# A change to a kernel

A Trainium2 kernel in Tile for eight cores. Each change is traced through the code before it is run; then its result is given, and at the end why.

## The inputs

From the reference program:

~~~python
D_MODEL = 1024
BATCH = 1
SEQ = 512
DEPTH = 1
GRID_W = 64
CTX_LEN = 256
EPS = 1e-6
MLA_HEADS = 8
MLA_NOPE = 64
MLA_ROPE = 32
MLA_V_HEAD = 64
MLA_Q_LORA = 384
MLA_KV_LORA = 256
MLA_WIDTH = MLA_HEADS * MLA_V_HEAD
MLA_SCALE = (MLA_NOPE + MLA_ROPE) ** -0.5
ROPE_AXIS_DIM = MLA_ROPE // 2
ROPE_THETA = 10000.0
Q_BLOCK = 128
GLA_HEADS = 4
GLA_HEAD_K = 128
GLA_HEAD_V = 128
GLA_KEY = GLA_HEADS * GLA_HEAD_K
GLA_VALUE = GLA_HEADS * GLA_HEAD_V
GLA_QSCALE = GLA_HEAD_K ** -0.5
GATE_RANK = 16
GATE_NORM = 16.0
GLA_CHUNK = 64
D_FF = 2816
CONV_W = 3
IN_SPLITS = (MLA_Q_LORA, MLA_KV_LORA, MLA_ROPE, GLA_KEY, GLA_KEY, GLA_VALUE, GLA_VALUE, 2 * GATE_RANK, 2 * D_MODEL)
IN_COLS = sum(IN_SPLITS)
kernel_name = "hybrid_mla_gla_convglu_dit"
~~~

The reference program's inputs, by name, type and shape, before any split over the cores:

~~~text
x: bfloat16 [1, 512, 1024]
c: bfloat16 [1, 1024]
ctx: bfloat16 [1, 256, 1024]
c_ctx: bfloat16 [1024]
w_ada: bfloat16 [1, 1024, 6144]
b_ada: bfloat16 [1, 6144]
norm1_g: bfloat16 [1, 1024]
w_in: bfloat16 [1, 1024, 4800]
q_norm_g: bfloat16 [1, 384]
w_uq: bfloat16 [1, 384, 768]
kv_norm_g: bfloat16 [1, 256]
w_ukv: bfloat16 [1, 256, 1024]
gla_w_decay: bfloat16 [1, 2, 16, 512]
gla_b_decay: bfloat16 [1, 2, 512]
gla_norm_g: bfloat16 [1, 128]
w_br_mla: bfloat16 [1, 512, 1024]
w_br_gla: bfloat16 [1, 512, 1024]
w_out: bfloat16 [1, 1024, 1024]
norm2_g: bfloat16 [1, 1024]
w_up: bfloat16 [1, 1024, 5632]
conv_w: bfloat16 [1, 3, 3, 2816]
conv_b: bfloat16 [1, 2816]
w_down: bfloat16 [1, 2816, 1024]
final_g: bfloat16 [1024]
~~~

## The kernel

This version passes the check below.

~~~python
import numpy as np
import ml_dtypes
from concourse import mybir
import concourse.bass as bass
BF = mybir.dt.bfloat16
F32 = mybir.dt.float32
FR = mybir.dt.float32r
ACT = mybir.ActivationFunctionType
ALU = mybir.AluOpType
AX = mybir.AxisListType
G8 = [list(range(8))]
EPS = 1e-6
PERSIST = set(
    "mod1 hl hc kvg qg h2g0 h2g1 ident vrow xo wbm wbg wo cw cwT ones sc brow wa2 vec gr_ mlr gtr gtm wug wuv wd xT gfb warm_src dg gp ms2 mod2".split()
)
ALIAS = {"gm": "wlr", "dk": "xno", "eb": "hof", "sth": "wa1"}
def input_shard_spec():
    return {}
def _bf(a):
    return np.asarray(a, dtype=np.float32).astype(ml_dtypes.bfloat16)
def _consts():
    ident = np.eye(128, dtype=np.float32)
    blk = np.kron(np.eye(2), np.ones((64, 64)))
    per_dir = []
    s = np.arange(128)
    for d in range(2):
        lower = (s[:, None] <= s[None, :]) if d == 0 else (s[:, None] >= s[None, :])
        L = lower * blk
        U = blk - L
        swap = ident
        tot = np.zeros((128, 2))
        tot[:64, 0] = 1
        tot[64:, 1] = 1
        par = np.zeros((128, 2))
        par[:, d] = 1
        sel = np.zeros((128, 1))
        sel[16 * d:16 * d + 16] = 1
        sel[32] = 1
        per_dir.append(np.concatenate([L / 16, U / 16, L, swap, tot / 16, par, sel], axis=1))
    cdir = _bf(np.stack(per_dir))
    t = np.arange(512)
    row, col = (t // 64).astype(np.float64), (t % 64).astype(np.float64)
    inv = 10000.0 ** (-np.arange(0, 16, 2) / 16.0)
    ar, ac = row[:, None] * inv, col[:, None] * inv
    ang = np.concatenate([ar, ar, ac, ac], axis=1)
    tq = np.concatenate([np.cos(ang).T, np.sin(ang).T], axis=0)
    tk = np.zeros((8, 64, 96))
    for r in range(8):
        tk[r, :, :64] = tq[:, 64 * r:64 * r + 64]
        tk[r, :32, 64:] = 1.0
    return _bf(ident), cdir, tq.astype(np.float32), tk.astype(np.float32)
def kernel(tc, ins, outs):
    nc = tc.nc
    out = outs[0]
    V, S, P, T, SY = nc.vector, nc.scalar, nc.gpsimd, nc.tensor, nc.sync
    ident_np, cdir_np, tq_np, tk_np = _consts()
    ident_d = nc.inline_tensor(ident_np, name="c_ident")
    cdir_d = nc.inline_tensor(cdir_np, name="c_dir")
    tq_d = nc.inline_tensor(tq_np, name="c_tq")
    tk_d = nc.inline_tensor(tk_np, name="c_tk")
    ET = mybir.EngineType
    regs = [ET.SP, ET.Activation, ET.DVE]
    cvec_src = (ins["c"][0], ins["c_ctx"])
    pid = nc.partition_id(engines=regs)
    dr = nc.snap(pid % 2, engines=regs)
    gh = nc.snap(pid // 2, engines=[ET.SP, ET.Activation])
    x, ctx = ins["x"][0], ins["ctx"][0]
    w_in, w_ada = ins["w_in"][0], ins["w_ada"][0]
    from contextlib import ExitStack
    with ExitStack() as es:
        sb = es.enter_context(tc.sbuf_pool(name="sb", bufs=1))
        wk = es.enter_context(tc.sbuf_pool(name="wk", bufs=2))
        ps = es.enter_context(tc.psum_pool(name="ps", bufs=1))
        def mm(name, shape=(128, 512), dt=F32):
            return ps.tile(list(shape), dt, name=name, tag="mm", bufs=3)
        def one(name, shape=(128, 512), dt=F32):
            return ps.tile(list(shape), dt, name=name, tag="one", bufs=1)
        def wide(name, shape=(128, 1024), dt=F32):
            return ps.tile(list(shape), dt, name=name, tag="wide", bufs=2)
        es.enter_context(tc.manual_schedule(engines={ET.PE, ET.DVE, ET.Activation, ET.SP, ET.Pool}))
        early = tc.sbuf_pool(name="early", bufs=1)
        pools = {"cur": early.__enter__()}
        def T_(shape, name, dt=BF):
            keep = name in PERSIST or pools["cur"] is None
            return (sb if keep else pools["cur"]).tile(list(shape), dt, name=name, tag=ALIAS.get(name, name))
        SYNC = mybir.DependencyInfo(mybir.DependencyClass.Sync, mybir.DependencyReason.DATA)
        def after(inst, name):
            tc.add_manual_dep(inst.ins, name, SYNC, reason="queue order")
        chain = []
        def ld(dst, src, depth=0, eng=None):
            i = (eng or SY).dma_start(out=dst, in_=src)
            if depth:
                if len(chain) >= depth:
                    after(i, chain[-depth].ins.name)
                chain.append(i)
            return i
        wada_v = w_ada.rearrange("(p k) c -> p k c", k=8)
        win_v = w_in.rearrange("(k p) c -> p k c", p=128)
        cvec = T_([128, 2, 8], "cvec")
        ld(cvec[:, 0, :], ins["c"][0].rearrange("(p k) -> p k", k=8))
        ld(cvec[:, 1, :], ins["c_ctx"].rearrange("(p k) -> p k", k=8), eng=S)
        S.preload_act_table_set("natural_log_exp_and_others")
        wa1 = T_([128, 8, 256], "wa1")
        brow = T_([1, 768], "brow")
        xo = T_([96, 1024], "xo")
        ld(xo[0:64, :], x[bass.ds(pid * 64, 64), :])
        ld(xo[64:96, :], ctx[bass.ds(pid * 32, 32), :], eng=S)
        ld(wa1[:], wada_v[:, :, bass.ds(pid * 256, 256)])
        ld(brow[:, 0:256], ins["b_ada"][:, bass.ds(pid * 256, 256)], eng=S)
        ident = T_([128, 128], "ident")
        vrow1 = T_([8, 128], "vrow1")
        vrow = T_([22, 128], "vrow")
        def small_loads():
            P.dma_start(out=ident[:], in_=ident_d[:, :])
            P.dma_start(out=vrow1[:], in_=ins["norm1_g"][0].rearrange("(k p) -> k p", p=128))
            o = 0
            for nm, n in (("q_norm_g", 3), ("kv_norm_g", 2), ("norm2_g", 8), ("final_g", 8), ("gla_norm_g", 1)):
                a = ins[nm]
                a = a if len(a.shape) == 1 else a[0]
                P.dma_start(out=vrow[o:o + n, :], in_=a.rearrange("(k p) -> k p", p=128))
                vof[nm] = (o, n)
                o += n
        vof = {}
        wlr = T_([128, 8, 768], "wlr")
        DEP = 2
        ld(wlr[:, :, 384:640], win_v[:, :, 384:640], DEP)
        ld(wlr[:, :, 704:736], win_v[:, :, 640:672])
        ld(wlr[:, :, 640:672], win_v[:, :, 2720:2752])
        ones = T_([128, 128], "ones")
        V.memset(ones[:], 1.0)
        epst = sb.tile([128, 1], F32, name="epst")
        V.memset(epst[:], EPS)
        def rsqrt(dst, src, n=128):
            S.activation(dst, src, ACT.Ln, bias=epst[0:n, :])
            S.activation(dst, dst, ACT.Exp, scale=-0.5)
        e = T_([128, 16], "silu_e", F32)
        cv = cvec[:].rearrange("p c k -> p (c k)")
        V.tensor_scalar(e[:], cv, -80.0, None, ALU.max)
        S.activation(e[:], e[:], ACT.Exp, scale=-1.0)
        V.tensor_scalar(e[:], e[:], 1.0, None, ALU.add)
        V.reciprocal(e[:], e[:])
        sc = T_([128, 2, 8], "sc")
        V.tensor_tensor(sc[:].rearrange("p c k -> p (c k)"), cv, e[:], ALU.mult)
        def mod_part(name, w, nblk, boff):
            pm = mm(f"pm_{name}", (128, nblk, 2))
            for b in range(nblk):
                for k in range(8):
                    T.matmul(pm[:, b, :], w[:, k, b * 128:(b + 1) * 128], sc[:, :, k], start=(k == 0), stop=False)
                T.matmul(pm[:, b, :], brow[:, boff + b * 128:boff + (b + 1) * 128], ones[0:1, 0:2], start=False, stop=True)
            return pm
        col = {}
        def open_col(dsts):
            stack = ExitStack()
            cc = stack.enter_context(tc.collective(replica_groups=G8, shared_outs=dsts, sems=len(dsts)))
            col.update(cc=cc, sems=list(cc.sems), stack=stack)
        def send(dst, src, pattern, kind):
            rs = col["sems"].pop()
            inc = col["cc"].remote_dma_broadcast_einops(dst, src, remote_sem=rs, **{kind: pattern})
            return lambda: col["cc"].wait_inc(rs, inc, acquire=[dst])
        def bcast(dst, src, pattern, kind):
            send(dst, src, pattern, kind)()
        mod1 = T_([128, 8, 4], "mod1", F32)
        hl = T_([128, 8, 512], "hl")
        hc = T_([128, 8, 256], "hc")
        kvg = T_([128, 3, 8, 96], "kvg")
        qg = T_([128, 3, 8, 64], "qg")
        mod2 = T_([128, 8, 4], "mod2", F32)
        gr_ = T_([128, 8, 64], "gr_")
        gtr = T_([128, 8, 64], "gtr")
        gtm = T_([128, 8, 2, 64], "gtm")
        mlr = T_([128, 8, 64], "mlr")
        h2g = [T_([128, 8, 4, 64], f"h2g{h}") for h in range(2)]
        hlv = hl[:].rearrange("p k (r f) -> p k r f", f=64)
        hcv = hc[:].rearrange("p k (r f) -> p k r f", f=32)
        gtv = gtm[:].rearrange("p r g f -> p r (g f)")
        h2v = [t[:].rearrange("p r b f -> p r (b f)") for t in h2g]
        open_col([mod1[:], hlv, hcv, kvg[:], qg[:], gtr[:], gr_[:], mod2[:], mlr[:], gtv, h2v[0], h2v[1]])
        small_loads()
        P.memset(wlr[:, :, 672:704], 0.0)
        qs = T_([128, 3, 64], "qs")
        kvs = T_([128, 3, 96], "kvs")
        P.memset(kvs[:, 2, :], 0.0)
        glT = T_([33, 768], "glT")
        P.memset(glT[32:33, :], 1.0)
        ka = T_([128, 768], "ka", FR)
        qa = T_([128, 512], "qa", FR)
        nmx = T_([128, 4], "nmx")
        mrow = T_([1, 512], "mrow")
        v2 = T_([128, 2, 2, 128], "v2")
        P.memset(v2[:], 0.0)
        lnq = T_([128, 1], "lnq", F32)
        P.memset(lnq[:], float(np.log(128.0 ** -0.5)))
        warm_src = T_([128, 512], "warm_src")
        P.memset(warm_src[:], 0.0)
        def warm(n, name):
            p = mm(name)
            for _ in range(n):
                T.matmul(p[:], ones[:], warm_src[:], start=True, stop=True)
        junko = wk.tile([96, 1024], BF, name="junko", tag="junk", bufs=1)
        sso = T_([96, 2], "sso", F32)
        S.activation(junko[:], xo[:], ACT.Square, scale=1.0 / 32.0, accum_out=sso[:, 0:1])
        rsqrt(sso[:, 1:2], sso[:, 0:1], 96)
        identf = T_([128, 128], "identf", F32)
        V.tensor_copy(identf[:], ident[:])
        xno = T_([96, 1024], "xno", F32)
        V.tensor_scalar(xno[:], xo[:], sso[:, 1:2], None, ALU.mult)
        pm1 = mod_part("a", wa1, 2, 0)
        ms1 = T_([128, 4], "ms1", F32)
        i_ms1 = V.tensor_copy(ms1[:], pm1[:].rearrange("p b c -> p (b c)"))
        bcast(mod1[:], ms1[:], "R p f -> S p R f", "repeat")
        after(ld(wlr[:, :, 0:384], win_v[:, :, 0:384], DEP), i_ms1.ins.name)
        tk = T_([128, 96], "tk", F32)
        ld(tk[64:128, :], tk_d[bass.ds(pid, 1), :, :].rearrange("a p c -> (a p) c"))
        wkv = T_([128, 8, 256], "wkv")
        ld(wkv[:, :, 0:128], win_v[:, :, bass.ds(gh * 128 + 1184, 128)], DEP)
        pho = wide("pho", (128, 8, 128))
        for k in range(8):
            T.transpose(pho[:, k, 0:96], xno[:, k * 128:(k + 1) * 128], identf[0:96, 0:96])
        n1 = T_([128, 8], "n1", F32)
        pv1 = mm("pv1", (128, 8), BF)
        T.transpose(pv1[:], vrow1[:], ident[0:8, 0:8])
        V.tensor_copy(n1[:], pv1[:])
        m1v = mod1[:].rearrange("p r (b c) -> p (r b) c", c=2)
        g1 = T_([128, 2, 8], "g1", F32)
        sh1 = T_([128, 2, 8], "sh1", F32)
        for c in range(2):
            V.scalar_tensor_tensor(g1[:, c, :], m1v[:, 8:16, c], 1.0, n1[:], ALU.add, ALU.mult)
            V.tensor_copy(sh1[:, c, :], m1v[:, 0:8, c])
        hown = T_([128, 8, 96], "hown")
        hof = T_([128, 8, 96], "hof", F32)
        hlo = T_([128, 8, 96], "hlo")
        V.tensor_tensor(hof[:, :, 0:64], pho[:, :, 0:64], g1[:, 0, :].unsqueeze(2).to_broadcast([128, 8, 64]), ALU.mult)
        V.tensor_tensor(hof[:, :, 0:64], hof[:, :, 0:64], sh1[:, 0, :].unsqueeze(2).to_broadcast([128, 8, 64]), ALU.add)
        for k in range(4):
            S.activation(hof[:, k, 64:96], pho[:, k, 64:96], ACT.Identity, scale=g1[:, 1, k:k + 1], bias=sh1[:, 1, k:k + 1])
        i_hown = V.tensor_copy(hown[:, :, 0:64], hof[:, :, 0:64])
        V.tensor_tensor(hof[:, 4:8, 64:96], pho[:, 4:8, 64:96], g1[:, 1, 4:8].unsqueeze(2).to_broadcast([128, 4, 32]), ALU.mult)
        V.tensor_tensor(hof[:, 4:8, 64:96], hof[:, 4:8, 64:96], sh1[:, 1, 4:8].unsqueeze(2).to_broadcast([128, 4, 32]), ALU.add)
        S.copy(hown[:, :, 64:96], hof[:, :, 64:96])
        w_hl = send(hlv, hown[:, :, 0:64], "R p k f -> S p k R f", "repeat")
        w_hc = send(hcv, hown[:, :, 64:96], "R p k f -> S p k R f", "repeat")
        w_hl()
        w_hc()
        V.tensor_tensor(hlo[:], hof[:], hown[:], ALU.subtract)
        after(ld(wkv[:, :, 128:256], win_v[:, :, bass.ds(gh * 128 + 1696, 128)], DEP), i_hown.ins.name)
        wdr = T_([33, 128], "wdr")
        wdec = T_([33, 128], "wdec")
        ld(wdr[0:32, :], ins["gla_w_decay"][0].rearrange("a r c -> (a r) c")[:, bass.ds(gh * 128, 128)])
        ld(wdr[32:33, :], ins["gla_b_decay"][0][bass.ds(dr, 1), bass.ds(gh * 128, 128)])
        cdir = T_([128, 517], "cdir")
        ld(cdir[:], cdir_d[bass.ds(dr, 1), :, :].rearrange("a p c -> p (a c)"))
        Lc, Uc, Mk = (cdir[:, i * 128:(i + 1) * 128] for i in range(3))
        tot, par = cdir[:, 512:514], cdir[:, 514:516]
        wuq = T_([128, 3, 128], "wuq")
        ld(wuq[:, :, 0:96], ins["w_uq"][0].rearrange("(k p) c -> p k c", p=128)[:, :, bass.ds(pid * 96, 96)], DEP)
        wuk = T_([128, 2, 128], "wuk")
        ld(wuk[:], ins["w_ukv"][0].rearrange("(k p) c -> p k c", p=128)[:, :, bass.ds(pid * 128, 128)], DEP)
        tq = T_([128, 512], "tq", F32)
        ld(tq[64:128, :], tq_d[:, :])
        cw = T_([10, 352], "cw")
        ld(cw[0:9, :], ins["conv_w"][0].rearrange("a b c -> (a b) c")[:, bass.ds(pid * 352, 352)])
        ld(cw[9:10, :], ins["conv_b"][:, bass.ds(pid * 352, 352)])
        wq = T_([128, 8, 128], "wq")
        ld(wq[:], win_v[:, :, bass.ds(gh * 128 + 672, 128)], DEP)
        DEP = 3
        wgt = T_([128, 3, 8, 128], "wgt")
        for g, c0 in ((2, gh * 128 + 2208), (1, pid * 128 + 3776), (0, pid * 128 + 2752)):
            ld(wgt[:, g, :, :], win_v[:, :, bass.ds(c0, 128)], DEP)
        ld(brow[:, 256:768], ins["b_ada"][:, bass.ds(pid * 512 + 2048, 512)])
        wa2 = T_([128, 8, 512], "wa2")
        for q in range(2):
            ld(wa2[:, q * 4:q * 4 + 4, :], wada_v[:, q * 4:q * 4 + 4, bass.ds(pid * 512 + 2048, 512)], DEP)
        wbg = T_([128, 4, 1024], "wbg")
        wbm = T_([128, 4, 1024], "wbm")
        wo = T_([128, 8, 1024], "wo")
        for t, nm, nk in ((wbg, "w_br_gla", 4), (wbm, "w_br_mla", 4), (wo, "w_out", 8)):
            v = ins[nm][0].rearrange("(k p) c -> p k c", p=128)
            for q in range(0, nk, 2):
                ld(t[:, q:q + 2, :], v[:, q:q + 2, :], DEP)
        wup_v = ins["w_up"][0].rearrange("(k p) c -> p k c", p=128)
        wug = T_([128, 8, 352], "wug")
        wuv = T_([128, 8, 352], "wuv")
        for t, c0 in ((wug, 2816), (wuv, 0)):
            for q in range(2):
                ld(t[:, q * 4:q * 4 + 4, :], wup_v[:, q * 4:q * 4 + 4, bass.ds(pid * 352 + c0, 352)], DEP)
        wd = T_([128, 3, 1024], "wd")
        wdn = ins["w_down"][0]
        ld(wd[:, 0:2, :], wdn[bass.ds(pid * 352, 256), :].rearrange("(k p) c -> p k c", p=128), DEP)
        ld(wd[0:96, 2, :], wdn[bass.ds(pid * 352 + 256, 96), :], DEP)
        gfb = T_([128, 512], "gfb")
        for i in range(2):
            ld(gfb[i * 64:(i + 1) * 64, :], ins["final_g"][i * 512:(i + 1) * 512].partition_broadcast(64), DEP)
        pv = mm("pv", (128, 22), BF)
        T.transpose(pv[:], vrow[:], ident[0:22, 0:22])
        vec = T_([128, 22], "vec", F32)
        def vcol(nm):
            o, n = vof[nm]
            return vec[:, o:o + n]
        pxo = mm("pxo", (128, 512), BF)
        for k in range(8):
            T.transpose(pxo[:, k * 64:(k + 1) * 64], xo[0:64, k * 128:(k + 1) * 128], ident[0:64, 0:64])
        xT = T_([128, 512], "xT")
        S.copy(xT[:], pxo[:])
        warm(10, "warm_b")
        kr = wlr[:, :, 704:736].rearrange("p k (a h e) -> p k a h e", a=2, h=2)
        ro = wlr[:, :, 736:768].rearrange("p k (a h e) -> p k a h e", a=2, h=2)
        for a in range(2):
            V.tensor_scalar(ro[:, :, a, 0, :], kr[:, :, a, 1, :], -1.0, None, ALU.mult)
            V.tensor_copy(ro[:, :, a, 1, :], kr[:, :, a, 0, :])
        V.tensor_copy(vec[:], pv[:])
        plr = mm("plr", (128, 480))
        for b in (3, 4, 0, 1, 2, 5):
            n = 64 if b < 3 else 96
            of = b * 64 if b < 3 else 192 + (b - 3) * 96
            for k in range(8):
                T.matmul(plr[:, of:of + n], wlr[:, k, b * 128:(b + 1) * 128], hown[:, k, 0:n], start=(k == 0), stop=False)
                T.matmul(plr[:, of:of + n], wlr[:, k, b * 128:(b + 1) * 128], hlo[:, k, 0:n], start=False, stop=(k == 7))
        sq = T_([128, 384], "sq")
        S.activation(sq[:, 192:384], plr[:, 192:384], ACT.Square, scale=1.0 / 16.0)
        S.activation(sq[:, 0:192], plr[:, 0:192], ACT.Square, scale=384 ** -0.5)
        pss = mm("pss", (128, 160))
        for b in range(2):
            T.matmul(pss[:, 64:160], ones[:], sq[:, 192 + b * 96:288 + b * 96], start=(b == 0), stop=(b == 1))
        for b in range(3):
            T.matmul(pss[:, 0:64], ones[:], sq[:, b * 64:(b + 1) * 64], start=(b == 0), stop=(b == 2))
        rlr = T_([128, 160], "rlr", F32)
        rsqrt(rlr[:], pss[:])
        V.tensor_copy(kvs[0:32, 2, :], plr[0:32, 384:480])
        t1 = T_([128, 96], "t1", F32)
        t2 = T_([128, 96], "t2", F32)
        V.tensor_tensor(t1[64:96, :], plr[64:96, 384:480], tk[64:96, :], ALU.mult)
        V.tensor_tensor(t2[64:96, :], plr[96:128, 384:480], tk[96:128, :], ALU.mult)
        V.tensor_tensor(kvs[64:96, 2, :], t1[64:96, :], t2[64:96, :], ALU.add)
        V.tensor_tensor(kvs[96:128, 2, :], t1[64:96, :], t2[64:96, :], ALU.add)
        for b in range(2):
            V.scalar_tensor_tensor(kvs[:, b, :], plr[:, 192 + b * 96:288 + b * 96], vcol("kv_norm_g")[:, b:b + 1], rlr[:, 64:160], ALU.mult, ALU.mult)
        for b in range(3):
            V.scalar_tensor_tensor(qs[:, b, :], plr[:, b * 64:b * 64 + 64], vcol("q_norm_g")[:, b:b + 1], rlr[:, 0:64], ALU.mult, ALU.mult)
        w_kv = send(kvg[:], kvs[:], "R p b f -> S p b R f", "repeat")
        w_q = send(qg[:], qs[:], "R p b f -> S p b R f", "repeat")
        w_kv()
        w_q()
        wr = wuq[:, :, 64:96].rearrange("p k (a h e) -> p k a h e", a=2, h=2)
        wt = wuq[:, :, 96:128].rearrange("p k (a h e) -> p k a h e", a=2, h=2)
        for a in range(2):
            P.tensor_scalar(wt[:, :, a, 0, :], wr[:, :, a, 1, :], -1.0, None, ALU.mult)
            P.tensor_copy(wt[:, :, a, 1, :], wr[:, :, a, 0, :])
        P.tensor_copy(ka[64:128, :], kvg[64:128, 2, :, :].rearrange("p r f -> p (r f)"))
        pkT = one("pkT")
        for k in range(8):
            T.matmul(pkT[:], wkv[:, k, 0:128], hl[:, k, :], start=(k == 0), stop=(k == 7))
        sel = T_([33, 1], "sel", F32)
        V.tensor_copy(sel[:], cdir[0:33, 516:517])
        V.tensor_scalar(wdec[:], wdr[:], sel[:], None, ALU.mult)
        lsg = T_([128, 6, 128], "lsg")
        ab = T_([128, 6, 128], "ab", F32)
        vk = T_([128, 6, 256], "vk")
        dk = T_([128, 6, 128], "dk", F32)
        dec = T_([128, 12], "dec", F32)
        kd = T_([128, 6, 128], "kd")
        def htile(j, k):
            return hl[:, k, j * 128:(j + 1) * 128] if j < 4 else hc[:, k, (j - 4) * 128:(j - 3) * 128]
        def kv_pair(j0, copy):
            pk = mm(f"pk{j0}", (128, 2, 256))
            for i in range(2):
                for k in range(8):
                    T.matmul(pk[:, i, :], htile(j0 + i, k), wkv[:, k, :], start=(k == 0), stop=(k == 7))
            copy(vk[:, j0:j0 + 2, :], pk[:])
        gts = T_([128, 8, 64], "gts")
        gtsm = T_([128, 8, 2, 64], "gtsm")
        gm = T_([128, 3, 512], "gm", F32)
        c80 = T_([128, 1], "c80", F32)
        V.memset(c80[:], 80.0)
        pgt_ = {}
        def gate_mm(g):
            pgt_[g] = mm(f"pgt_{g}")
            for k in range(8):
                T.matmul(pgt_[g][:], wgt[:, g, k, :], hl[:, k, :], start=(k == 0), stop=(k == 7))
        def gate(g, step):
            m = gm[:, g, :]
            if step == 0:
                S.activation(m, pgt_[g][:], ACT.Relu, bias=c80[:])
                S.activation(m, m, ACT.Exp, scale=-1.0, bias=c80[:])
                return
            S.activation(m, m, ACT.Ln, bias=1.0)
            mv = m.rearrange("p (s f) -> p s f", f=64)
            if g < 2:
                S.activation(gtsm[:, :, g, :], mv, ACT.Exp, scale=-1.0)
                return
            S.activation(m, m, ACT.Exp, scale=-1.0)
            V.scalar_tensor_tensor(gts[:], pgt_[g][:].rearrange("p (s f) -> p s f", f=64), vcol("gla_norm_g"), mv, ALU.mult, ALU.mult)
        kv_pair(4, V.tensor_copy)
        S.copy(glT[0:32, 512:768].rearrange("p (r f) -> p r f", f=32), kvg[0:32, 2, :, 64:96])
        V.tensor_copy(glT[0:32, 0:512].rearrange("p (r f) -> p r f", f=64), kvg[0:32, 2, :, 0:64])
        for c in range(2):
            P.tensor_copy(v2[c * 64:c * 64 + 64, :, c, :], vk[c * 64:c * 64 + 64, 4:6, 128:256])
        pg = wide("pg", (128, 6, 128))
        for j in (4, 5, 0, 1, 2, 3):
            T.matmul(pg[:, j, :], glT[:, j * 128:(j + 1) * 128], wdec[:], start=True, stop=True)
        def log_sig(j0, n):
            a = ab[:, j0:j0 + n, :]
            S.activation(a, pg[:, j0:j0 + n, :], ACT.Abs)
            S.activation(a, a, ACT.Exp, scale=-1.0)
            S.activation(a, a, ACT.Ln, bias=1.0)
            V.scalar_tensor_tensor(lsg[:, j0:j0 + n, :], pg[:, j0:j0 + n, :], 0.0, a, ALU.min, ALU.subtract)
        kvf = kvg[:].rearrange("p b r f -> p b (r f)")
        qf = qg[:].rearrange("p b r f -> p b (r f)")
        pqq = mm("pqq")
        for k in range(3):
            T.matmul(pqq[:], wuq[:, k, :], qf[:, k, :], start=(k == 0), stop=(k == 2))
        pkn = {}
        for n0, n in ((0, 512), (512, 256)):
            pkn[n0] = mm(f"pkn{n0}", (64, n))
            for k in range(2):
                T.matmul(pkn[n0][:], wuk[:, k, 0:64], kvf[:, k, n0:n0 + n], start=(k == 0), stop=(k == 1))
        log_sig(4, 2)
        V.tensor_tensor(qa[64:128, :], pqq[64:128, :], tq[64:128, :], ALU.mult)
        log_sig(0, 4)
        S.copy(qa[0:64, :], pqq[0:64, :])
        S.copy(ka[0:64, 0:512], pkn[0][:])
        V.tensor_copy(ka[0:64, 512:768], pkn[512][:])
        kv_pair(0, S.copy)
        pu4 = mm("pu4", (128, 268))
        for i in range(2):
            T.matmul(pu4[:, i * 128:(i + 1) * 128], Uc, lsg[:, 4 + i, :], start=True, stop=True)
        for j in range(6):
            T.matmul(pu4[:, 256 + 2 * j:258 + 2 * j], lsg[:, j, :], tot, start=True, stop=True)
        pu0 = mm("pu0", (128, 4, 128))
        for i in range(4):
            T.matmul(pu0[:, i, :], Uc, lsg[:, i, :], start=True, stop=True)
        S.activation(dk[:, 4:6, :], pu4[:, 0:256].rearrange("p (i f) -> p i f", i=2), ACT.Exp)
        S.activation(dk[:, 0:4, :], pu0[:], ACT.Exp)
        S.activation(dec[:], pu4[:, 256:268], ACT.Exp)
        P.tensor_tensor(kd[:, 4:6, :], vk[:, 4:6, 0:128], dk[:, 4:6, :], ALU.mult)
        nmf = T_([128, 4], "nmf", F32)
        def row_max(j):
            pw = wide(f"pw{j}", (128, 768))
            for n0, n in ((0, 512), (512, 256)):
                T.matmul(pw[:, n0:n0 + n], qa[:, j * 128:(j + 1) * 128], ka[:, n0:n0 + n], start=True, stop=True)
            V.reduce_max(nmf[:, j:j + 1], pw[:], axis=AX.X)
        row_max(0)
        row_max(1)
        pb = mm("pb")
        for j in range(4):
            T.matmul(pb[:, j * 128:(j + 1) * 128], lsg[:, j, :], Lc, start=True, stop=True)
        eb = T_([128, 512], "eb", F32)
        en = T_([128, 512], "en", F32)
        kv_pair(2, S.copy)
        S.activation(en[:], pb[:], ACT.Exp, scale=-1.0)
        S.activation(eb[:], pb[:], ACT.Exp, bias=lnq[:])
        P.tensor_tensor(kd[:, 0:4, :], vk[:, 0:4, 0:128], dk[:, 0:4, :], ALU.mult)
        cwT = T_([128, 3, 10], "cwT", F32)
        dg = T_([128, 2, 9, 128], "dg")
        msz = [128, 128, 96]
        pcw = mm("pcw", (128, 3, 10), BF)
        for m in range(3):
            T.transpose(pcw[0:msz[m], m, :], cw[:, m * 128:m * 128 + msz[m]], ident[0:10, 0:10])
        for m in range(3):
            S.copy(cwT[0:msz[m], m, :], pcw[0:msz[m], m, :])
        for m in range(2):
            P.tensor_tensor(dg[:, m, :, :], ident[:].unsqueeze(1).to_broadcast([128, 9, 128]), cwT[:, m, 0:9].unsqueeze(2).to_broadcast([128, 9, 128]), ALU.mult)
        gp = T_([128, 3, 10, 66], "gp")
        P.memset(gp[:], 0.0)
        row_max(2)
        row_max(3)
        V.tensor_scalar(nmx[:], nmf[:], -1.0, None, ALU.mult)
        pq = mm("pq")
        for k in range(8):
            T.matmul(pq[:], wq[:, k, :], hl[:, k, :], start=(k == 0), stop=(k == 7))
        pmr = mm("pmr", (1, 512))
        for j in range(4):
            T.matmul(pmr[:, j * 128:(j + 1) * 128], nmx[:, j:j + 1], ident[:], start=True, stop=True)
        S.copy(mrow[:], pmr[:])
        qe = T_([128, 512], "qe", FR)
        ke = T_([128, 512], "ke", FR)
        V.tensor_tensor(ke[:], pkT[:], en[:], ALU.mult)
        puc = one("puc", (128, 4, 128))
        pul = wide("pul", (128, 8, 128))
        for i in range(2):
            T.matmul(puc[:, 2 * i:2 * i + 2, :], kd[:, 4 + i, :], v2[:, i, :, :], start=True, stop=True)
        for c in range(2):
            h = slice(c * 64, c * 64 + 64)
            for j in range(4):
                T.matmul(pul[:, c * 4 + j, :], kd[h, j, :], vk[h, j, 128:256], start=True, stop=True)
        V.tensor_tensor(qe[:], pq[:], eb[:], ALU.mult)
        pt_ = {}
        pos = wide("pos")
        poo, psm = pos[:, 0:512], pos[:, 512:1024]
        def s_t(j):
            pst = mm(f"pst{j}")
            T.matmul(pst[:], ka[:, j * 128:(j + 1) * 128], qa[:], start=True, stop=False)
            T.matmul(pst[:], ones[0:1, :], mrow[:], start=False, stop=True)
            pt_[j] = wk.tile([128, 512], BF, name=f"pt{j}", tag="pt", bufs=4)
            S.activation(pt_[j][:], pst[:], ACT.Exp, scale=float(96 ** -0.5))
        def pv_(j):
            T.matmul(psm, ones[:], pt_[j][:], start=(j == 0), stop=(j == 5))
            T.matmul(poo, vp[:, j, :], pt_[j][:], start=(j == 0), stop=(j == 5))
        s_t(0)
        sth = T_([128, 8, 128], "sth", FR)
        st = T_([128, 2, 128], "st", F32)
        def dyn(i, n):
            return dr * (n - 1 - 2 * i) + i
        def dynb(i):
            p0, p1 = ((ch % 2) * 4 + ch // 2 for ch in (i, 7 - i))
            return dr * (p1 - p0) + p0
        V.tensor_copy(st[:, 0, :], puc[:, bass.ds(dyn(0, 4), 1), :].rearrange("p a f -> p (a f)"))
        prev = st[:, 0, :]
        for i in range(1, 4):
            nxt = st[:, i % 2, :] if i < 3 else sth[:, bass.ds(dyn(0, 8), 1), :].rearrange("p a f -> p (a f)")
            V.scalar_tensor_tensor(nxt, prev, dec[:, bass.ds(dyn(i, 4) + 8, 1)], puc[:, bass.ds(dyn(i, 4), 1), :].rearrange("p a f -> p (a f)"), ALU.mult, ALU.add)
            prev = nxt
        wvp = T_([128, 2, 2, 64], "wvp")
        for k in range(2):
            P.tensor_tensor(wvp[:, k, :, :], wuk[:, k, 64:128].unsqueeze(1).to_broadcast([128, 2, 64]), par.unsqueeze(2).to_broadcast([128, 2, 64]), ALU.mult)
        vp = T_([128, 6, 128], "vp")
        for j0 in (0, 3):
            pvv = mm(f"pvv{j0}", (128, 3, 128))
            for i in range(3):
                for k in range(2):
                    T.matmul(pvv[:, i, :], kvf[:, k, (j0 + i) * 128:(j0 + i + 1) * 128], wvp[:, k, :, :].rearrange("p a f -> p (a f)"), start=(k == 0), stop=(k == 1))
            S.copy(vp[:, j0:j0 + 3, :], pvv[:])
        s_t(1)
        at = T_([128, 4, 128], "at")
        pa = mm("pa")
        for j in range(4):
            sl = slice(j * 128, (j + 1) * 128)
            T.matmul(pa[:, sl], ke[:, sl], qe[:, sl], start=True, stop=True)
        s_t(2)
        pv_(0)
        for i in range(7):
            nxt = sth[:, bass.ds(dyn(i + 1, 8), 1), :].rearrange("p a f -> p (a f)")
            V.scalar_tensor_tensor(nxt, prev, dec[:, bass.ds(dyn(i, 8), 1)], pul[:, bass.ds(dynb(i), 1), :].rearrange("p a f -> p (a f)"), ALU.mult, ALU.add)
            prev = nxt
            if i == 2:
                V.tensor_tensor(at[:], pa[:].rearrange("p (j f) -> p j f", j=4), Mk.unsqueeze(1).to_broadcast([128, 4, 128]), ALU.mult)
        s_t(3)
        pv_(1)
        s_t(4)
        pv_(2)
        gate_mm(2)
        s_t(5)
        pv_(3)
        gate(2, 0)
        gs = T_([128, 8, 64], "gs")
        po = one("po")
        for j in range(4):
            sl = slice(j * 128, (j + 1) * 128)
            T.matmul(po[:, sl], vk[:, j, 128:256], at[:, j, :], start=True, stop=False)
            for c in range(2):
                s2 = slice(j * 128 + c * 64, j * 128 + c * 64 + 64)
                T.matmul(po[:, s2], sth[:, 2 * j + c, :], qe[:, s2], start=False, stop=(c == 1))
        pv_(4)
        pv_(5)
        gate(2, 1)
        V.tensor_copy(gs[:].rearrange("p s f -> p (s f)"), po[:])
        bcast(gtr[:], gts[:], "R p S f -> S p R f", "rearrange")
        bcast(gr_[:], gs[:], "R p S f -> S p R f", "rearrange")
        pm2 = mod_part("b", wa2, 4, 256)
        ms2 = T_([128, 4], "ms2", F32)
        V.tensor_copy(ms2[:], pm2[:, :, 0])
        bcast(mod2[:], ms2[:], "R p f -> S p R f", "repeat")
        m2 = mod2[:].rearrange("p r b -> p (r b)")
        gt1, sh2, sc2, gt2 = (m2[:, i * 8:(i + 1) * 8] for i in range(4))
        rc = T_([128, 512], "rc", F32)
        S.activation(rc[:], psm, ACT.Ln)
        S.activation(rc[:], rc[:], ACT.Exp, scale=-1.0)
        mls = T_([128, 8, 64], "mls")
        V.tensor_tensor(mls[:].rearrange("p s f -> p (s f)"), poo, rc[:], ALU.mult)
        bcast(mlr[:], mls[:], "R p S f -> S p R f", "rearrange")
        gate_mm(1)
        gate_mm(0)
        for step in range(2):
            for g in (1, 0):
                gate(g, step)
        bcast(gtv, gtsm[:].rearrange("p s g f -> p s (g f)"), "R p S f -> S p R f", "rearrange")
        warm(8, "warm_c")
        early.__exit__(None, None, None)
        late = es.enter_context(tc.sbuf_pool(name="late", bufs=1, reuse_waits="tile"))
        pools["cur"] = late
        def bc(ap, n=8):
            return ap.unsqueeze(2).to_broadcast([128, n, 64])
        def v3(t):
            return t[:].rearrange("p (b f) -> p b f", f=64)
        og = T_([128, 256], "og", F32)
        og3 = og[:].rearrange("p (h f) -> p h f", h=4)
        grv = gr_[:].rearrange("p (h d) f -> p h d f", d=2)
        V.tensor_tensor(og3, grv[:, :, 0, :], grv[:, :, 1, :], ALU.add)
        sqo = T_([128, 256], "sqo")
        S.activation(sqo[:], og[:], ACT.Square, scale=128 ** -0.5)
        pso = mm("pso", (128, 256))
        T.matmul(pso[:], ones[:], sqo[:], start=True, stop=True)
        warm(5, "warm_d")
        ro_ = T_([128, 256], "ro_", F32)
        rsqrt(ro_[:], pso[:])
        V.tensor_tensor(og3, og3, gtr[:, 0:8:2, :], ALU.mult)
        yg = T_([128, 256], "yg")
        V.tensor_tensor(yg[:], og[:], ro_[:], ALU.mult)
        pbg = mm("pbg")
        for b in range(8):
            for k in range(4):
                T.matmul(pbg[:, b * 64:(b + 1) * 64], wbg[:, k, b * 128:(b + 1) * 128], yg[:, k * 64:(k + 1) * 64], start=(k == 0), stop=(k == 3))
        mg2 = T_([128, 512], "mg2")
        V.tensor_tensor(v3(mg2), v3(pbg), gtm[:, :, 1, :], ALU.mult)
        om = T_([128, 256], "om")
        mrv = mlr[:].rearrange("p (h d) f -> p h d f", d=2)
        V.tensor_tensor(om[:].rearrange("p (h f) -> p h f", h=4), mrv[:, :, 0, :], mrv[:, :, 1, :], ALU.add)
        pmx = wide("pmx")
        px = [pmx[:, (b // 4) * 512 + (b % 4) * 64:(b // 4) * 512 + (b % 4) * 64 + 64] for b in range(8)]
        pbm = wide("pbm")
        def gla_mix(b):
            for k in range(8):
                T.matmul(px[b], wo[:, k, b * 128:(b + 1) * 128], mg2[:, k * 64:(k + 1) * 64], start=(k == 0 and b % 4 == 0), stop=False)
        mgb = T_([128, 512], "mgb")
        for h in range(2):
            for b in range(4 * h, 4 * h + 4):
                for k in range(4):
                    T.matmul(pbm[:, h * 512 + (b % 4) * 64:h * 512 + (b % 4) * 64 + 64], wbm[:, k, b * 128:(b + 1) * 128], om[:, k * 64:(k + 1) * 64], start=(k == 0), stop=(k == 3))
            V.tensor_tensor(v3(mgb)[:, 4 * h:4 * h + 4, :], pbm[:, h * 512:h * 512 + 256].rearrange("p (b f) -> p b f", f=64), gtm[:, 4 * h:4 * h + 4, 0, :], ALU.mult)
        for b in range(8):
            gla_mix(b)
        x1 = T_([128, 512], "x1", F32)
        x1g = T_([128, 512], "x1g", F32)
        g2 = T_([128, 8], "g2", F32)
        V.scalar_tensor_tensor(g2[:], sc2, 1.0, vcol("norm2_g"), ALU.add, ALU.mult)
        s2_ = T_([128, 512], "s2_")
        p_n2 = mm("p_n2", (128, 64))
        for h in range(2):
            for b in range(4 * h, 4 * h + 4):
                for k in range(8):
                    T.matmul(px[b], wo[:, k, b * 128:(b + 1) * 128], mgb[:, k * 64:(k + 1) * 64], start=False, stop=(k == 7 and b % 4 == 3))
            for b in range(4 * h, 4 * h + 4):
                cs = slice(b * 64, b * 64 + 64)
                V.scalar_tensor_tensor(x1[:, cs], px[b], gt1[:, b:b + 1], xT[:, cs], ALU.mult, ALU.add)
            hs = slice(h * 256, h * 256 + 256)
            S.activation(s2_[:, hs], x1[:, hs], ACT.Square, scale=1.0 / 32.0)
        sh2b = T_([128, 8], "sh2b")
        V.tensor_copy(sh2b[:], sh2)
        pub = mm("pub", (128, 6))
        for i in range(6):
            w, m = (wug, wuv)[i // 3], i % 3
            n = msz[m]
            for k in range(8):
                T.matmul(pub[0:n, i:i + 1], w[:, k, m * 128:m * 128 + n], sh2b[:, k:k + 1], start=(k == 0), stop=(k == 7))
        for b in range(8):
            T.matmul(p_n2[:], ones[:], s2_[:, b * 64:(b + 1) * 64], start=(b == 0), stop=(b == 7))
        warm(14, "warm_e")
        V.tensor_tensor(v3(x1g), v3(x1), bc(g2[:]), ALU.mult)
        r2 = T_([128, 64], "r2", F32)
        rsqrt(r2[:], p_n2[:])
        h2 = T_([128, 512], "h2")
        for h in range(2):
            V.tensor_tensor(v3(h2)[:, 4 * h:4 * h + 4, :], v3(x1g)[:, 4 * h:4 * h + 4, :], r2[:].unsqueeze(1).to_broadcast([128, 4, 64]), ALU.mult)
            bcast(h2v[h], h2[:, h * 256:h * 256 + 256], "R p f -> S p R f", "repeat")
        col["stack"].close()
        drs = [T_([128, 8, 4, 64], f"drr{h}") for h in range(2)]
        oall = [T_([128, 8, 256], f"oall{h}") for h in range(2)]
        drv = [t[:].rearrange("p r b f -> p r (b f)") for t in drs]
        open_col([drv[0], drv[1], oall[0][:], oall[1][:]])
        x1h = T_([128, 512], "x1h")
        x1l = T_([128, 512], "x1l")
        def perm(t):
            return t[:].rearrange("p (b s f) -> p s b f", s=2, f=64)
        x1p = x1[:].rearrange("p (s b f) -> p s b f", s=2, f=64)
        S.copy(perm(x1h), x1p)
        V.tensor_tensor(perm(x1l), x1p, perm(x1h), ALU.subtract)
        ub = T_([128, 6], "ub", F32)
        V.memset(ub[:], 0.0)
        for i in range(6):
            n = msz[i % 3]
            V.tensor_copy(ub[0:n, i:i + 1], pub[0:n, i:i + 1])
        gl = T_([128, 3, 512], "gl")
        ac = T_([128, 3, 512], "ac")
        cv2 = T_([96, 512], "cv2", F32)
        pgt = [mm(f"pgt{m}") for m in range(3)]
        for h in range(2):
            for m in range(3):
                n = msz[m]
                for k in range(4 * h, 4 * h + 4):
                    T.matmul(pgt[m][0:n, :], wug[:, k, m * 128:m * 128 + n], h2g[h][:, :, k % 4, :], start=(k == 0), stop=(k == 7))
        for m in (0, 1):
            S.activation(gp[:, m, 1:9, 1:65], pgt[m][:].rearrange("p (r f) -> p r f", f=64), ACT.Identity, bias=ub[:, m:m + 1])
        V.tensor_scalar(gp[0:96, 2, 1:9, 1:65], pgt[2][0:96, :].rearrange("p (r f) -> p r f", f=64), ub[0:96, 2:3], None, ALU.add)
        cvv = cv2[:].rearrange("p (r f) -> p r f", f=64)
        for t in range(9):
            dy, dx = t // 3, t % 3
            src = gp[0:96, 2, dy:dy + 8, dx:dx + 64]
            if t == 0:
                V.tensor_scalar(cvv, src, cwT[0:96, 2, 0:1], None, ALU.mult)
            else:
                V.scalar_tensor_tensor(cvv, src, cwT[0:96, 2, t:t + 1], cvv, ALU.mult, ALU.add)
        def val(m):
            n = msz[m]
            pvl = (one if m == 0 else mm)(f"pvl{m}")
            for k in range(8):
                T.matmul(pvl[0:n, :], wuv[:, k, m * 128:m * 128 + n], h2g[k // 4][:, :, k % 4, :], start=(k == 0), stop=(k == 7))
            return pvl
        pvl = [val(0)]
        pfw = wide("pfw")
        for b in range(4):
            f = pfw[:, (b // 2) * 512 + (b % 2) * 128:(b // 2) * 512 + (b % 2) * 128 + 128]
            T.matmul(f, x1h[:, b * 128:(b + 1) * 128], ident[:], start=(b % 2 == 0), stop=False)
            T.matmul(f, x1l[:, b * 128:(b + 1) * 128], ident[:], start=False, stop=False)
        pcv = wide("pcv")
        for m in range(2):
            for t in range(9):
                dy, dx = t // 3, t % 3
                T.matmul(pcv[:, m * 512:(m + 1) * 512], dg[:, m, t, :], gp[:, m, dy:dy + 8, dx:dx + 64], start=(t == 0), stop=(t == 8))
            S.activation(gl[:, m, :], pcv[:, m * 512:(m + 1) * 512], ACT.Gelu, bias=cwT[:, m, 9:10])
        pvl += [val(1), val(2)]
        S.activation(gl[0:96, 2, :], cv2[:], ACT.Gelu, bias=cwT[0:96, 2, 9:10])
        S.preload_act_table_set("natural_log_exp_and_others")
        for m in range(3):
            n = msz[m]
            V.scalar_tensor_tensor(ac[0:n, m, :], pvl[m][0:n, :], ub[0:n, 3 + m:4 + m], gl[0:n, m, :], ALU.add, ALU.mult)
        pairm = T_([128, 128], "pairm", F32)
        for i in range(2):
            P.tensor_copy(pairm[:, i * 64:(i + 1) * 64], ident[:, 0:64])
            P.tensor_tensor(pairm[:, i * 64:(i + 1) * 64], pairm[:, i * 64:(i + 1) * 64], ident[:, 64:128], ALU.add)
        for h in range(2):
            dn = T_([128, 8, 4, 64], f"dn{h}")
            blocks = (2 * h, 2 * h + 4, 2 * h + 1, 2 * h + 5)
            pd = []
            for i, b in enumerate(blocks):
                p = (one if i == 0 else mm)(f"pdn{b}")
                for m in range(2):
                    T.matmul(p[:], wd[:, m, b * 128:(b + 1) * 128], ac[:, m, :], start=(m == 0), stop=False)
                pd.append(p)
            for i, b in enumerate(blocks):
                T.matmul(pd[i][:], wd[0:96, 2, b * 128:(b + 1) * 128], ac[0:96, 2, :], start=False, stop=True)
                src = pd[i][:].rearrange("p (s f) -> p s f", f=64)
                if i % 2:
                    S.activation(dn[:, :, i, :], src, ACT.Copy, scale=gt2[:, b:b + 1])
                else:
                    V.tensor_scalar(dn[:, :, i, :], src, gt2[:, b:b + 1], None, ALU.mult)
            bcast(drv[h], dn[:].rearrange("p s b f -> p s (b f)"), "R p S f -> S p R f", "rearrange")
        x2g = T_([128, 512], "x2g", F32)
        s3 = T_([128, 512], "s3")
        ss = T_([128, 2], "ss", F32)
        for h in range(2):
            for b in range(2):
                f = pfw[:, h * 512 + b * 128:h * 512 + b * 128 + 128]
                for r in range(8):
                    T.matmul(f, drs[h][:, r, 2 * b:2 * b + 2, :].rearrange("p b f -> p (b f)"), ident[:], start=False, stop=(r == 7 and b == 1))
            hs = slice(h * 256, h * 256 + 256)
            S.activation(s3[:, hs], pfw[:, h * 512:h * 512 + 256], ACT.Square, scale=1.0 / 32.0, accum_out=ss[:, h:h + 1])
            V.tensor_tensor(x2g[:, hs], pfw[:, h * 512:h * 512 + 256], gfb[:, hs], ALU.mult)
        pss3 = mm("pss3", (128, 1))
        for h in range(2):
            T.matmul(pss3[:], pairm[:], ss[:, h:h + 1], start=(h == 0), stop=(h == 1))
        r3 = T_([128, 1], "r3", F32)
        rsqrt(r3[:], pss3[:])
        os_ = T_([128, 512], "os_")
        V.tensor_scalar(os_[:, 0:256], x2g[:, 0:256], r3[:], None, ALU.mult)
        S.activation(os_[:, 256:512], x2g[:, 256:512], ACT.Copy, scale=r3[:])
        ov = out[0].rearrange("(r t) c -> t r c", t=64)
        for h in range(2):
            bcast(oall[h][:], os_[:, h * 256:(h + 1) * 256], "R p f -> S p R f", "repeat")
            for i in range(2):
                (SY if i else S).dma_start(out=ov[:, :, i * 512 + h * 256:i * 512 + h * 256 + 256], in_=oall[h][i * 64:(i + 1) * 64, :, :])
        col["stack"].close()
~~~

## The check

Each version is built for the chip and then run in the instruction-level simulator with its race detector on. The run must end, and the outputs must be finite and agree with the reference within bounds. A version can fail by a data race, a semaphore race, a deadlock, NaN or inf, wrong values, a read of memory that it has not written, or a refusal by the build. The simulator fills memory that was never written with NaN and refuses most reads of bytes that still belong to an earlier tile. Tile gives a tile its slot at its first write; tiles of one tag take their slots in the order in which the code first writes them, while other ready work may be reordered; a deadlock over slots is found when the kernel is built. The race detector takes semaphore waits and drains, with what follows from them, as order. Queue order serves between TensorE's matmuls and transposes, except in the row-tile case below; on another engine it does not order a compute instruction's write after an earlier compute instruction's read, whatever the distance. It also counts as data races, when nothing orders them, two engines on one PSUM bank and 32-partition quadrant, reads included; two matmuls from different row tiles of one tiling mode into one bank and quadrant; and two Pool instructions in which different Q7 cores both read or both write the same 16 partitions, the cores being counted from each operand's start partition. A wait on an engine's compute instruction covers its earlier compute instructions. Most reads of SBUF or PSUM bytes last written under another tensor's name are refused, padding included.

## Change 1, to the kernel above

~~~diff
--- before.py
+++ after.py
@@ -346,6 +346,11 @@
             P.tensor_scalar(wt[:, :, a, 0, :], wr[:, :, a, 1, :], -1.0, None, ALU.mult)
             P.tensor_copy(wt[:, :, a, 1, :], wr[:, :, a, 0, :])
         P.tensor_copy(ka[64:128, :], kvg[64:128, 2, :, :].rearrange("p r f -> p (r f)"))
+        wvp = T_([128, 2, 2, 64], "wvp")
+        for k in range(2):
+            P.tensor_tensor(wvp[:, k, :, :], wuk[:, k, 64:128].unsqueeze(1).to_broadcast([128, 2, 64]), par.unsqueeze(2).to_broadcast([128, 2, 64]), ALU.mult)
+        npar = T_([128, 2], "npar", F32)
+        V.tensor_scalar(npar[:], par, -1.0, 1.0, ALU.mult, ALU.add)
         pkT = one("pkT")
         for k in range(8):
             T.matmul(pkT[:], wkv[:, k, 0:128], hl[:, k, :], start=(k == 0), stop=(k == 7))
@@ -382,12 +387,13 @@
                 S.activation(m, pgt_[g][:], ACT.Relu, bias=c80[:])
                 S.activation(m, m, ACT.Exp, scale=-1.0, bias=c80[:])
                 return
-            S.activation(m, m, ACT.Ln, bias=1.0)
             mv = m.rearrange("p (s f) -> p s f", f=64)
+            V.tensor_scalar(m, m, 1.0, None, ALU.add)
             if g < 2:
-                S.activation(gtsm[:, :, g, :], mv, ACT.Exp, scale=-1.0)
+                with nc.allow_low_precision(reason="gate is sent in bf16"):
+                    V.reciprocal(gtsm[:, :, g, :], mv)
                 return
-            S.activation(m, m, ACT.Exp, scale=-1.0)
+            V.reciprocal(m, m)
             V.scalar_tensor_tensor(gts[:], pgt_[g][:].rearrange("p (s f) -> p s f", f=64), vcol("gla_norm_g"), mv, ALU.mult, ALU.mult)
         kv_pair(4, V.tensor_copy)
         S.copy(glT[0:32, 512:768].rearrange("p (r f) -> p r f", f=32), kvg[0:32, 2, :, 64:96])
@@ -408,17 +414,15 @@
         pqq = mm("pqq")
         for k in range(3):
             T.matmul(pqq[:], wuq[:, k, :], qf[:, k, :], start=(k == 0), stop=(k == 2))
-        pkn = {}
+        pkn = wide("pkn", (64, 768))
         for n0, n in ((0, 512), (512, 256)):
-            pkn[n0] = mm(f"pkn{n0}", (64, n))
             for k in range(2):
-                T.matmul(pkn[n0][:], wuk[:, k, 0:64], kvf[:, k, n0:n0 + n], start=(k == 0), stop=(k == 1))
+                T.matmul(pkn[:, n0:n0 + n], wuk[:, k, 0:64], kvf[:, k, n0:n0 + n], start=(k == 0), stop=(k == 1))
+        V.tensor_tensor(qa[64:128, :], pqq[64:128, :], tq[64:128, :], ALU.mult)
         log_sig(4, 2)
-        V.tensor_tensor(qa[64:128, :], pqq[64:128, :], tq[64:128, :], ALU.mult)
+        V.tensor_copy(qa[0:64, :], pqq[0:64, :])
+        V.tensor_copy(ka[0:64, :], pkn[:])
         log_sig(0, 4)
-        S.copy(qa[0:64, :], pqq[0:64, :])
-        S.copy(ka[0:64, 0:512], pkn[0][:])
-        V.tensor_copy(ka[0:64, 512:768], pkn[512][:])
         kv_pair(0, S.copy)
         pu4 = mm("pu4", (128, 268))
         for i in range(2):
@@ -461,6 +465,14 @@
             P.tensor_tensor(dg[:, m, :, :], ident[:].unsqueeze(1).to_broadcast([128, 9, 128]), cwT[:, m, 0:9].unsqueeze(2).to_broadcast([128, 9, 128]), ALU.mult)
         gp = T_([128, 3, 10, 66], "gp")
         P.memset(gp[:], 0.0)
+        vp = T_([128, 6, 2, 64], "vp")
+        for j0 in (0, 3):
+            pvv = mm(f"pvv{j0}", (128, 3, 2, 64))
+            for i in range(3):
+                for k in range(2):
+                    T.matmul(pvv[:, i, :, :].rearrange("p a f -> p (a f)"), kvf[:, k, (j0 + i) * 128:(j0 + i + 1) * 128], wvp[:, k, :, :].rearrange("p a f -> p (a f)"), start=(k == 0), stop=(k == 1))
+            for a in range(2):
+                S.activation(vp[:, j0:j0 + 3, a, :], pvv[:, :, a, :], ACT.Identity, bias=npar[:, a:a + 1])
         row_max(2)
         row_max(3)
         V.tensor_scalar(nmx[:], nmf[:], -1.0, None, ALU.mult)
@@ -484,8 +496,7 @@
                 T.matmul(pul[:, c * 4 + j, :], kd[h, j, :], vk[h, j, 128:256], start=True, stop=True)
         V.tensor_tensor(qe[:], pq[:], eb[:], ALU.mult)
         pt_ = {}
-        pos = wide("pos")
-        poo, psm = pos[:, 0:512], pos[:, 512:1024]
+        pos = wide("pos", (128, 512))
         def s_t(j):
             pst = mm(f"pst{j}")
             T.matmul(pst[:], ka[:, j * 128:(j + 1) * 128], qa[:], start=True, stop=False)
@@ -493,8 +504,7 @@
             pt_[j] = wk.tile([128, 512], BF, name=f"pt{j}", tag="pt", bufs=4)
             S.activation(pt_[j][:], pst[:], ACT.Exp, scale=float(96 ** -0.5))
         def pv_(j):
-            T.matmul(psm, ones[:], pt_[j][:], start=(j == 0), stop=(j == 5))
-            T.matmul(poo, vp[:, j, :], pt_[j][:], start=(j == 0), stop=(j == 5))
+            T.matmul(pos[:], vp[:, j, :, :].rearrange("p a f -> p (a f)"), pt_[j][:], start=(j == 0), stop=(j == 5))
         s_t(0)
         sth = T_([128, 8, 128], "sth", FR)
         st = T_([128, 2, 128], "st", F32)
@@ -509,29 +519,19 @@
             nxt = st[:, i % 2, :] if i < 3 else sth[:, bass.ds(dyn(0, 8), 1), :].rearrange("p a f -> p (a f)")
             V.scalar_tensor_tensor(nxt, prev, dec[:, bass.ds(dyn(i, 4) + 8, 1)], puc[:, bass.ds(dyn(i, 4), 1), :].rearrange("p a f -> p (a f)"), ALU.mult, ALU.add)
             prev = nxt
-        wvp = T_([128, 2, 2, 64], "wvp")
-        for k in range(2):
-            P.tensor_tensor(wvp[:, k, :, :], wuk[:, k, 64:128].unsqueeze(1).to_broadcast([128, 2, 64]), par.unsqueeze(2).to_broadcast([128, 2, 64]), ALU.mult)
-        vp = T_([128, 6, 128], "vp")
-        for j0 in (0, 3):
-            pvv = mm(f"pvv{j0}", (128, 3, 128))
-            for i in range(3):
-                for k in range(2):
-                    T.matmul(pvv[:, i, :], kvf[:, k, (j0 + i) * 128:(j0 + i + 1) * 128], wvp[:, k, :, :].rearrange("p a f -> p (a f)"), start=(k == 0), stop=(k == 1))
-            S.copy(vp[:, j0:j0 + 3, :], pvv[:])
-        s_t(1)
         at = T_([128, 4, 128], "at")
         pa = mm("pa")
         for j in range(4):
             sl = slice(j * 128, (j + 1) * 128)
             T.matmul(pa[:, sl], ke[:, sl], qe[:, sl], start=True, stop=True)
+        s_t(1)
         s_t(2)
         pv_(0)
         for i in range(7):
             nxt = sth[:, bass.ds(dyn(i + 1, 8), 1), :].rearrange("p a f -> p (a f)")
             V.scalar_tensor_tensor(nxt, prev, dec[:, bass.ds(dyn(i, 8), 1)], pul[:, bass.ds(dynb(i), 1), :].rearrange("p a f -> p (a f)"), ALU.mult, ALU.add)
             prev = nxt
-            if i == 2:
+            if i == 6:
                 V.tensor_tensor(at[:], pa[:].rearrange("p (j f) -> p j f", j=4), Mk.unsqueeze(1).to_broadcast([128, 4, 128]), ALU.mult)
         s_t(3)
         pv_(1)
@@ -555,23 +555,20 @@
         V.tensor_copy(gs[:].rearrange("p s f -> p (s f)"), po[:])
         bcast(gtr[:], gts[:], "R p S f -> S p R f", "rearrange")
         bcast(gr_[:], gs[:], "R p S f -> S p R f", "rearrange")
+        mls = T_([128, 8, 64], "mls")
+        S.copy(mls[:].rearrange("p s f -> p (s f)"), pos[:])
+        bcast(mlr[:], mls[:], "R p S f -> S p R f", "rearrange")
         pm2 = mod_part("b", wa2, 4, 256)
         ms2 = T_([128, 4], "ms2", F32)
         V.tensor_copy(ms2[:], pm2[:, :, 0])
         bcast(mod2[:], ms2[:], "R p f -> S p R f", "repeat")
         m2 = mod2[:].rearrange("p r b -> p (r b)")
         gt1, sh2, sc2, gt2 = (m2[:, i * 8:(i + 1) * 8] for i in range(4))
-        rc = T_([128, 512], "rc", F32)
-        S.activation(rc[:], psm, ACT.Ln)
-        S.activation(rc[:], rc[:], ACT.Exp, scale=-1.0)
-        mls = T_([128, 8, 64], "mls")
-        V.tensor_tensor(mls[:].rearrange("p s f -> p (s f)"), poo, rc[:], ALU.mult)
-        bcast(mlr[:], mls[:], "R p S f -> S p R f", "rearrange")
         gate_mm(1)
         gate_mm(0)
-        for step in range(2):
-            for g in (1, 0):
-                gate(g, step)
+        for g in (1, 0):
+            gate(g, 0)
+            gate(g, 1)
         bcast(gtv, gtsm[:].rearrange("p s g f -> p s (g f)"), "R p S f -> S p R f", "rearrange")
         warm(8, "warm_c")
         early.__exit__(None, None, None)
@@ -603,7 +600,11 @@
         V.tensor_tensor(v3(mg2), v3(pbg), gtm[:, :, 1, :], ALU.mult)
         om = T_([128, 256], "om")
         mrv = mlr[:].rearrange("p (h d) f -> p h d f", d=2)
-        V.tensor_tensor(om[:].rearrange("p (h f) -> p h f", h=4), mrv[:, :, 0, :], mrv[:, :, 1, :], ALU.add)
+        rc = T_([128, 256], "rc", F32)
+        for d in range(2):
+            o_, s_ = slice(d * 64, d * 64 + 64), slice(64 - d * 64, 128 - d * 64)
+            V.reciprocal(rc[o_, :].rearrange("p (h f) -> p h f", h=4), mrv[s_, :, d, :])
+            V.tensor_tensor(om[o_, :].rearrange("p (h f) -> p h f", h=4), mrv[o_, :, d, :], rc[o_, :].rearrange("p (h f) -> p h f", h=4), ALU.mult)
         pmx = wide("pmx")
         px = [pmx[:, (b // 4) * 512 + (b % 4) * 64:(b // 4) * 512 + (b % 4) * 64 + 64] for b in range(8)]
         pbm = wide("pbm")
~~~

### Trace

1. Hunks in order.
   - Hunk 1: `wvp` moves up on Pool; new `npar` [128,2] F32 on DVE from `par`.
   - Hunk 2: the gate's Ln/Exp become a DVE add and reciprocal on `gm`; `gtsm` and `gts` are now finished on DVE.
   - Hunk 3: `pkn` goes from two `mm` tiles to one `wide` tile (64,768); the copies to `qa[0:64]` and `ka[0:64]` go to DVE.
   - Hunk 4: `vp` becomes [128,6,2,64], made before `row_max(2)`, with bias `npar`.
   - Hunks 5 and 6: `pos` shrinks to one bank, and `pv_` is one matmul.
   - Hunk 7: the old `wvp`/`vp` go; `pa` precedes `s_t(1)`; `at` moves from i==2 to i==6.
   - Hunk 8: `mls` is a plain copy of `pos`, sent before `mod2`; the gate order is g by g.
   - Hunk 9: `rc` is now 256 wide in the late pool; `om` is numerator times reciprocal, with shifted partitions.

2. Hunk 1, names and bytes. `wvp` reads `wuk[:, k, 64:128]` and `par = cdir[:, 514:516]`. Both loads are written above, on the SP queue, and depend at most on `i_hown`, a DVE instruction earlier than the new `V.tensor_scalar(npar...)`. So DVE waiting on `cdir` cannot hold up its own producer. `par` is 1 in column d on all 128 partitions, so `npar` = 1·(−1)+1 = 0 in column d and 1 in the other: exact.

3. Are the Pool neighbours of `wvp` a Q7 hazard? Before it is `P.tensor_copy(ka[64:128, :], kvg[64:128, ...])`, with cores counted from partition 64; `wvp` spans 128 partitions. The two share no bytes: `kvg`/`ka` against `wuk`, `cdir`, `wvp`. The two `wvp` trips read `par` with the same cores on the same partitions. After them come the `v2` copies, on `vk`. No pair overlaps in bytes, but the `ka` copy and `wvp` do use different cores on partitions 64-127, which counts as a race when nothing orders them.

4. Hunk 2, values. m = relu(x+80), then exp(80−m), at most e^80 ≈ 5.5e34, finite in fp32. Adding 1 and taking the reciprocal gives sigmoid, at least 1.8e-35. `V.tensor_scalar(m, m, 1.0, None, ALU.add)` works in place with identical patterns, so no shifted overlap arises. For g=2, `V.reciprocal(m, m)` feeds the STT, which has one PSUM tensor (`pgt_[2]`) and one SBUF tensor. The Trainium skill warns that a DVE queue alone does not make a same-engine read-after-write safe; Tile emits the waits for tracked tiles, and `m`/`mv` are views of one tile `gm`.

5. Low precision: the reciprocal with a bf16 output `gtsm[:, :, g, :]` sits inside `nc.allow_low_precision(...)`. Hunk 9's reciprocal writes `rc`, declared F32. Shapes: `gtsm[:, :, g, :]` and `mv` are both [128,8,64].

6. Hunk 3, PSUM. `pkn` is 768·4 = 3072 bytes, two banks in a `wide` slot of 4096. The matmuls write 0:512 (bank 0) and 512:768 (bank 1), each inside one bank, each group opened by `start=(k == 0)` in its own bank. Total banks stay 3+1+4 = 8.

7. Can the `wide` tag deadlock? Order: `pho`, `pg`, `pkn`, `pw0`, `pw1`, `pw2`, `pw3`, `pul`, `pos`, `pbm`, `pmx`, `pfw`, `pcv`. `pg` and `pkn` hold the two slots. `pkn` is released by `V.tensor_copy(ka[0:64, :], pkn[:])`; `pg` by the STT of `log_sig(0, 4)`. DVE's order is qa multiply, STT 4-5, `qa` copy, `ka` copy, STT 0-3. Those need `pqq`, `pkn`, `pg` and ACT's Abs/Exp/Ln, all issued on PE before `pk0`. Then `pw0` and `pw1` follow. No release waits on a later PE instruction.

8. Bank conflict between DVE and ACT in `pg`: ACT's Abs over j 0-3 lies in bank 0, while DVE's STT over 4-5 lies in bank 1. `pqq` and `pkn` are read by DVE alone now. `ka` rows 64-127 come from Pool, rows 0-63 from DVE: all 128 rows by 768 are written before `row_max(0)`. `qa` likewise.

9. Hunk 4. `pvv` is [128,3,2,64] = 1536 bytes, one bank. Each i group is closed after k=1 before the next opens, so the cleared bits of a finished group matter no more. ACT Identity reads `pvv[:, :, a, :]` as [128,3,64] into `vp[:, j0:j0+3, a, :]`, the same shape; its bias is an F32 [128,1] column. `kvf` and `wvp` are defined above. With j0 = 0 and 3 all six tiles of `vp` are written.

10. The `mm` tag by hand, three slots, in order of first writes from `pcw`: `pcw`, `pvv0`, `pvv3`, `pq`, `pmr`, `pst0`, `pa`, `pst1`, `pst2`, `pst3`.
    - `pq` needs ACT's `cwT` copies, ahead of the `vp` activations on ACT.
    - `pa` needs the `qe` multiply, which it reads anyway.
    - `pst3` needs one of `pa`, `pst1` and `pst2` released, `pa` by `at` at i==6. The DVE loop up to there needs `pul`, `dec`, `sth`, `Mk` and `pa`, whose matmuls, where there are any, precede `pst3` on PE.

    The later `at` delays but closes no cycle; `po`, its reader, comes after `pv_(3)`.

11. Hunks 5 and 6. `pos` is one bank with one group, `start` at j=0, `stop` at j=5. Matmuls between go to other tiles, hence other banks. By step 2, for d=0 rows 0-63 of `pos` hold the numerator and rows 64-127 the sum of exponentials, since those `vp` columns are 0+1. For d=1 the halves swap.

12. Hunk 8. `S.copy(mls..., pos[:])` follows `pv_(5)` and the old normalising is gone. `bcast(mlr...)` before `mod2` changes only which popped semaphore each uses; every core runs the same order, and each send still pops its own. Is a use of `mod2` or `mlr` now ahead of its wait? `gt1` and the others are views used in the late part, after both. The gate by g frees `pgt_[1]` after its Relu and `pgt_[0]` likewise; `gtsm` is full in both halves before the `gtv` send.

13. Hunk 9. `mrv` is "p (h d) f", so index d is the sender's parity. d=0: `o_` = 0:64, `s_` = 64:128, so `rc[0:64]` = 1/sum and `om[0:64]` = numerator·`rc`. d=1: `o_` = 64:128, `s_` = 0:64. Both match step 11, and `om` has all 128 rows written before the `wbm` matmuls.

14. Is the reciprocal from partitions 64-127 to 0-63 legal? One input, starts at quadrant boundaries. The Trainium skill treats an output in another quadrant than the last as merely held, and its hang rule concerns two SBUF inputs in different quadrants. `om`'s two inputs `mrv[o_]` and `rc[o_]` start together. `rc` is allocated after the late pool opens, and `rc[o_]` is written before it is read.

15. Accuracy: numerator and sum both travel in bf16, adding a relative error around 0.2-0.4 % in one branch. The sum is built after subtracting the row max in bf16, so it stays near or above order one: no zero to divide by. That error is like the other bf16 roundings.

16. Space: the early pool loses the 2048-byte `rc` and gains `npar`, 8 bytes of data padded to 32; the late pool gains 1024 bytes, while the early pool with `wlr`, `wgt`, `wkv`, `xno` and the rest shares that region.

17. Weighing. No place gives a certain failure. The riskiest new access is the half-swapped read `mrv[s_, :, d, :]`; it is closed by `npar` feeding the ones into exactly the opposite half of `vp`, and by `rc[o_, :]` aligning with `mrv[o_, ...]`. Remaining doubt lies in the bf16 sum against bounds not printed, and in builder checks on the bf16 reciprocal. The forecast is a pass.

Verdict before the run: it passes the check (chance of passing: 85 in 100).

### Result

The version passed the check.

## Why change 1 passed

A near version was refused by the build:

~~~text
AssertionError: tensor_scalar on nc.gpsimd: op0=add and op1=pow must each be one of bypass, add, subtract, mult, max, min, is_equal, is_gt, is_ge, is_le, is_lt, the Pool engine's TENSOR_SCALAR op set (neuron-cc: NCC_IXCG966 "Instruction engine check failed (Pool)"; a bit-vector op pair is a Vector-engine-only form there, NCC_IBIR766). not_equal and the bit-vector ops run on nc.vector.tensor_scalar; divide, pow, mod and abs_max on neither engine's tensor_scalar
~~~

From that version to this one:

~~~diff
--- before.py
+++ after.py
@@ -389,8 +389,10 @@
                 return
             mv = m.rearrange("p (s f) -> p s f", f=64)
+            V.tensor_scalar(m, m, 1.0, None, ALU.add)
             if g < 2:
-                P.tensor_scalar(gtsm[:, :, g, :], mv, 1.0, -1.0, ALU.add, ALU.pow)
+                with nc.allow_low_precision(reason="gate is sent in bf16"):
+                    V.reciprocal(gtsm[:, :, g, :], mv)
                 return
-            P.tensor_scalar(m, m, 1.0, -1.0, ALU.add, ALU.pow)
+            V.reciprocal(m, m)
             V.scalar_tensor_tensor(gts[:], pgt_[g][:].rearrange("p (s f) -> p s f", f=64), vcol("gla_norm_g"), mv, ALU.mult, ALU.mult)
         kv_pair(4, V.tensor_copy)
~~~

The change moves the softmax division to the receiver. `vp` now carries ones in the half of its columns that the head does not use: `npar` is `par` times -1 plus 1, added as the bias in `S.activation(vp[:, j0:j0+3, a, :], ..., bias=npar[:, a:a + 1])`. One `pos` group thus holds numerator and sum in opposite 64-row halves, and `mrv[s_, :, d, :]` picks the sum while `rc[o_, :]` lines up with `mrv[o_, :, d, :]`. Swapped halves would have divided by the wrong rows.

The place where the build is known to break is the gate. The near version wrote `P.tensor_scalar(m, m, 1.0, -1.0, ALU.add, ALU.pow)` and the same form into `gtsm`. The message states the rule: Pool's `tensor_scalar` accepts only a listed op set, `pow` is not in it, and `pow` is on neither engine's `tensor_scalar`, so changing the engine alone would not have helped. Here `V.tensor_scalar(m, m, 1.0, None, ALU.add)` uses only `add`, which the passing kernel already gives to Vector's `tensor_scalar` in `V.tensor_scalar(e[:], e[:], 1.0, None, ALU.add)`, and `V.reciprocal` does the division, for `gtsm` inside `nc.allow_low_precision(...)`. Relu bounds the exponent at 80, so the reciprocal's input stays finite.

On a chip. No chip run of this version is shown, and a pass in the simulator leaves that open.

The trace in hindsight. The forecast was right. Steps 4, 5 and 13 decided it: the gate's ops and values, and the matching halves. Step 8's banks hold: j 0-3 of `pg` fill 2048 bytes, and j 4-5 begin the next bank. Step 9's "the same shape", step 6's 3072 bytes and step 16's 2048, 8 and 1024 bytes recount correctly. The pass settles the doubts of steps 15 and 17: the bf16 sum stays within the bounds, and the builder takes the bf16 reciprocal. Step 16 formed no space total; the build settles it.

To carry over. When a transcendental is replaced by arithmetic on another engine, check each op of the pair against that engine's op set, and check the new input range; `pow` is refused in `tensor_scalar` on Pool and Vector alike.
